# A change to a kernel

A Trainium2 kernel in Tile for eight cores. Each change is traced through the code before it is run; then its result is given, and at the end why.

## The inputs

From the reference program:

~~~python
D_MODEL = 2048
BATCH = 1
SEQ = 256
DEPTH = 2
CHUNK = 64
Q_BLOCK = 128
SB_HEADS = 6
SB_HEAD_DIM = 128
SB_WIDTH = SB_HEADS * SB_HEAD_DIM
SSM_WIDTH = D_MODEL // 4
SSM_GROUP = 16
SSM_GROUPS = SSM_WIDTH // SSM_GROUP
SSM_STATE = 64
DSA_HEADS = 6
DSA_HEAD_DIM = 128
DSA_WIDTH = DSA_HEADS * DSA_HEAD_DIM
IDX_HEADS = 16
IDX_DIM = 64
DSA_MAX_TOPK = 256
REL_BUCKETS = 32
REL_MAX_DIST = 128
D_MIX = SB_WIDTH + SSM_WIDTH + DSA_WIDTH
D_FF = 5504
CONV_WIDTH = 3
N_MOD = 6
LN_EPS = 1e-5
DEEPNORM_ALPHA = (2 * DEPTH) ** 0.25
DEEPNORM_BETA = (8 * DEPTH) ** -0.25
IN_SIZES = (SB_WIDTH, SB_WIDTH, SB_WIDTH, SSM_WIDTH, DSA_WIDTH, DSA_WIDTH, DSA_WIDTH,
            IDX_HEADS * IDX_DIM, IDX_DIM, IDX_HEADS)
IN_COLS = sum(IN_SIZES)
IN_SPLIT_POINTS = tuple(int(s) for s in np.cumsum(IN_SIZES)[:-1])
kernel_name = "hybrid_sb_s5_dsa_deepnorm_adaln_trunk"
~~~

The reference program's inputs, by name, type and shape, before any split over the cores:

~~~text
x: bfloat16 [1, 256, 2048]
c: bfloat16 [1, 2048]
w_ada: bfloat16 [2, 2048, 12288]
b_ada: bfloat16 [2, 12288]
w_in: bfloat16 [2, 2048, 6224]
w_out: bfloat16 [2, 2048, 2048]
ssm_a_re: bfloat16 [2, 32, 64]
ssm_a_im: bfloat16 [2, 32, 64]
ssm_log_dt: bfloat16 [2, 32]
ssm_b_re: bfloat16 [2, 32, 64, 16]
ssm_b_im: bfloat16 [2, 32, 64, 16]
ssm_c_re: bfloat16 [2, 32, 16, 64]
ssm_c_im: bfloat16 [2, 32, 16, 64]
ssm_d: bfloat16 [2, 32, 16]
w_glu: bfloat16 [2, 512, 512]
b_glu: bfloat16 [2, 512]
rel_bias: bfloat16 [32, 6]
ln1_g: bfloat16 [2, 2048]
ln1_b: bfloat16 [2, 2048]
w_up: bfloat16 [2, 2048, 11008]
conv_w: bfloat16 [2, 3, 11008]
conv_b: bfloat16 [2, 11008]
w_down: bfloat16 [2, 5504, 2048]
ln2_g: bfloat16 [2, 2048]
ln2_b: bfloat16 [2, 2048]
~~~

## The kernel

This version passes the check below. Parts that the changes do not touch are left out, as marked.

~~~python
import math
from itertools import islice
import ml_dtypes
import numpy as np
import concourse.bass as bass
from concourse import mybir
BF = mybir.dt.bfloat16
F32 = mybir.dt.float32
AF = mybir.ActivationFunctionType
OP = mybir.AluOpType
AX = mybir.AxisListType
SYNC = mybir.DependencyInfo(mybir.DependencyClass.Sync, mybir.DependencyReason.DATA)
P = 128
T = 256
D = 2048
KT = 16
NFF = 688
NEG = -1e30
ALPHA = 4.0 ** 0.25
SC = 128 ** -0.5
EPS = 1e-5
MAGIC = 12582912.0
CORE = ("core_a", "core_b", "hbm")
GROUPS = [list(range(8))]
Q_OFF = dict(sbq=0, sbk=768, sbv=1536, ssm=2304, dq=2816, dk=3584, dv=4352, iq=5120, ik=6144, iw=6208)
# ... lines 26 to 39 left out
def _bucket(rel):
    n = abs(rel)
    b = n if n < 8 else 8 + sum(n >= x for x in (12, 16, 23, 32, 46, 64, 91))
    return b + (16 if rel > 0 else 0)
def _consts():
    i = np.arange(P)
    ident = np.eye(P, dtype=np.float32)
# ... lines 47 to 51 left out
    onehot = np.zeros((P, 512), np.float32)
# ... lines 53 to 56 left out
    tau = np.tile(np.arange(T, dtype=np.float32)[None], (P, 1))
# ... lines 58 to 69 left out
    own = np.zeros((8, P, P), np.float32)
    pc = np.zeros((8, P, 513), np.float32)
# ... lines 72 to 80 left out
def kernel(tc, ins, outs):
    nc = tc.nc
    pe, dve, act, pool, sp = nc.tensor, nc.vector, nc.scalar, nc.gpsimd, nc.sync
    pid = nc.partition_id()
# ... lines 85 to 87 left out
    own_d = nc.inline_tensor(own_np, "cst_own")
    pc_d = nc.inline_tensor(pc_np, "cst_pc")
    def within(v, hi):
        return nc.s_assert_within(v, 0, hi, skip_runtime_bounds_check_because="the core index is in range(8)")
    head = within(pid - (pid >= 6) - (pid >= 7) * (pid - 6), 5)
    isx = pid >= 6
    bias_scr = nc.dram_tensor("bias_scr", [P, 511], BF)
    def coll(out, in_, stream, **pat):
        with tc.collective(replica_groups=GROUPS, shared_outs=[out], sems=1, stream=stream) as cc:
            inc = cc.remote_dma_broadcast_einops(out, in_, remote_sem=cc.sems[0], **pat)
            cc.wait_inc(cc.sems[0], inc, acquire=[out])
# ... lines 99 to 103 left out
        nc.allow_non_contiguous_dma(reason="small parameter loads"),
    ):
        def psum(shape=(P, 512), dtype=F32, tag="mm", name="psmm"):
            return psp.tile(list(shape), dtype, tag=tag, bufs=4 if tag == "mm" else 2, name=name)
        def ptr(shape, dtype=BF):
            return psp.tile(list(shape), dtype, tag="tr", bufs=2, name="pstr")
        def tt(o, a, b, op, eng=dve):
            eng.tensor_tensor(o, a, b, op)
        c16 = cst.tile([16, 128], BF, name="c16")
        sp.dma_start(out=c16[:], in_=ins["c"][0].rearrange("(k p) -> k p", p=128))
        rbc = cst.tile([32, 1], BF, name="rbc")
        pool.dma_start(out=rbc[:], in_=ins["rel_bias"][:, bass.ds(head, 1)])
        pc = cst.tile([P, 513], F32, name="pc")
        own = cst.tile([P, P], BF, name="own")
        cb = cst.tile([P, 1280], BF, name="cb")
        act.dma_start(out=cb[:], in_=cb_d[:, :])
        barow = cst.tile([12, 256], BF, name="barow")
        act.dma_start(out=barow[:], in_=ins["b_ada"][:, :].rearrange("l (m f) -> (l m) f", m=6)[:, bass.ds(pid * 256, 256)])
        ident, negu, negones = cb[:, 0:128], cb[:, 128:256], cb[:, 256:384]
        sbneg, onehot = cb[:, 384:768], cb[0:32, 768:1279]
        NB = 12
        chain = []
        def wdma(out, in_):
            i = sp.dma_start(out=out, in_=in_)
            if len(chain) >= 3:
                tc.add_manual_dep(i.ins, chain[-3].ins.name, SYNC, reason="bounded weight prefetch")
            chain.append(i)
        def cols(dst, src, off, n):
            parts = 2 if n >= 128 else 1
            kk = KT // parts
            for h in range(parts):
                wdma(dst[:, h * kk:(h + 1) * kk, :], src[h * kk * P:(h + 1) * kk * P, bass.ds(off, n)].rearrange("(k p) f -> p k f", p=P))
        def ld_ada(t, l, m):
            cols(t[:, :, 0:256], ins["w_ada"][l], pid * 256 + m * D, 256)
        def ld_win0(t, l):
            cols(t[:, :, 0:64], ins["w_in"][l], pid * 64 + Q_OFF["ssm"], 64)
            cols(t[:, :, 64:128], ins["w_in"][l], Q_OFF["ik"], 64)
        def ld_winq(t, l, half):
            for j, nm in enumerate((("dq", "dk"), ("sbq", "sbk"))[half]):
                base = Q_OFF[nm]
                off = pid * 128 + base + isx * (Q_OFF["iq"] + 128 * (2 * half + j) - base - 768) + (pid >= 7) * 384
                cols(t[:, :, 128 * j:128 * j + 128], ins["w_in"][l], within(off, 6208 - 128), 128)
        def ld_winv(t, l):
            cols(t[:, :, 0:128], ins["w_in"][l], head * 128 + Q_OFF["sbv"], 128)
            cols(t[:, :, 128:256], ins["w_in"][l], head * 128 + Q_OFF["dv"], 128)
            cols(t[:, :, 256:272], ins["w_in"][l], Q_OFF["iw"], 16)
        def ld_wout(t, l, i):
            f = t[:].rearrange("p k f -> p (k f)")
            if i == 0:
                wdma(out=f[:, 0:D], in_=ins["w_out"][l, bass.ds(head * 128, 128), :])
                wdma(out=f[:, D:2 * D], in_=ins["w_out"][l, bass.ds(head * 128 + 1280, 128), :])
            else:
                wdma(out=f[0:64, 0:D], in_=ins["w_out"][l, bass.ds(pid * 64 + 768, 64), :])
        def ld_wup(t, l, i):
            src = ins["w_up"][l]
            if i < 4:
                cols(t[:, :, 0:256], src, pid * NFF + (i // 2) * 256 + (i % 2) * 5504, 256)
            elif i == 4:
                cols(t[:, :, 0:128], src, pid * NFF + 512, 128)
                cols(t[:, :, 128:256], src, pid * NFF + 512 + 5504, 128)
            else:
                cols(t[:, :, 0:48], src, pid * NFF + 640, 48)
                cols(t[:, :, 48:112], src, pid * NFF + 6128, 64)
        def ld_wdn(t, l, i):
            f = t[:].rearrange("p k f -> p (k f)")
            src = ins["w_down"][l]
            for j in range(2):
                k = 2 * i + j
                n = P if k < 5 else 48
                wdma(out=f[0:n, j * D:(j + 1) * D], in_=src[k * P:k * P + n, :])
        stream = []
        for l in range(2):
            if l == 0:
                stream += [(("ada", 0, m), ld_ada, (0, m)) for m in (0, 1)]
            stream += [(("win", l, 0), ld_win0, (l,)), (("win", l, 1), ld_winq, (l, 0)), (("win", l, 2), ld_winq, (l, 1)), (("win", l, 3), ld_winv, (l,))]
            stream += [(("ada", l, m), ld_ada, (l, m)) for m in (2, 3, 4, 5)]
            stream += [(("wout", l, i), ld_wout, (l, i)) for i in range(2)]
            if l == 0:
                stream += [(("ada", 1, m), ld_ada, (1, m)) for m in (0, 1)]
            stream += [(("wup", l, i), ld_wup, (l, i)) for i in range(6)]
            stream += [(("wdn", l, i), ld_wdn, (l, i)) for i in range(3)]
        W = {}
        pos = dict(next=0, done=0)
        def fill(limit=99):
            while pos["next"] < min(len(stream), pos["done"] + NB, limit):
                key, fn, args = stream[pos["next"]]
                W[key] = wp.tile([P, KT, 272], BF, tag="w", bufs=NB, name="w_" + "_".join(map(str, key)))
                fn(W[key], *args)
                pos["next"] += 1
        def done(*key):
            assert stream[pos["done"]][0] == key, (stream[pos["done"]][0], key)
            pos["done"] += 1
            fill()
        fill(2)
        xin = [wk.tile([P, D], BF, tag=f"recv{m}", name=f"xin{m}") for m in range(2)]
        for m in range(2):
            wdma(xin[m][:], ins["x"][0, m * P:(m + 1) * P, :])
        fill()
        cf = cst.tile([P, 572], F32, name="cf")
        act.dma_start(out=cf[:], in_=cf_d[:, :])
        identf, bo, tau, sel16 = cf[:, 0:128], cf[:, 128:256], cf[:, 256:512], cf[:, 512:528]
        hmask, bmb, bmc = cf[:, 528:560].rearrange("p (r h) -> p r h", r=2), cf[:, 560:568], cf[0:64, 568:572]
        lnrow = cst.tile([P, P], BF, name="lnrow")
        for t, nm in enumerate(("ln1_g", "ln1_b", "ln2_g", "ln2_b")):
            pool.dma_start(out=lnrow[t * 32:(t + 1) * 32, :], in_=ins[nm][:, :].rearrange("l (k p) -> (l k) p", p=P))
        a_re = cst.tile([P, 4], BF, name="a_re")
        a_im = cst.tile([P, 4], BF, name="a_im")
        ldt = cst.tile([P, 4], BF, name="ldt")
        pool.dma_start(out=a_re[:], in_=ins["ssm_a_re"].rearrange("l (i g) p -> (g p) (l i)", i=2))
        pool.dma_start(out=a_im[:], in_=ins["ssm_a_im"].rearrange("l (i g) p -> (g p) (l i)", i=2))
        for g in range(2):
            src = ins["ssm_log_dt"]
            pool.dma_start(
                out=ldt[64 * g:64 * g + 64, :],
                in_=src[:, :].rearrange("l (i g) -> g (l i)", g=2)[g:g + 1, :].to_broadcast([64, 4]),
            )
        b_re = cst.tile([P, 4, 16], BF, name="b_re")
        b_im = cst.tile([P, 4, 16], BF, name="b_im")
        pool.dma_start(out=b_re[:], in_=ins["ssm_b_re"].rearrange("l (i g) p h -> (g p) (l i) h", i=2))
        pool.dma_start(out=b_im[:], in_=ins["ssm_b_im"].rearrange("l (i g) p h -> (g p) (l i) h", i=2))
        c_re = cst.tile([64, 2, 64], BF, name="c_re")
        c_im = cst.tile([64, 2, 64], BF, name="c_im")
        pool.dma_start(out=c_re[:], in_=ins["ssm_c_re"].rearrange("l g h p -> (g h) l p"))
        pool.dma_start(out=c_im[:], in_=ins["ssm_c_im"].rearrange("l g h p -> (g h) l p"))
        dskb = cst.tile([64, 4], BF, name="dskb")
        pool.dma_start(out=dskb[:, 0:2], in_=ins["ssm_d"].rearrange("l g h -> (g h) l"))
        pool.dma_start(out=dskb[:, 2:4], in_=ins["b_glu"].rearrange("l f -> f l"))
        pool.dma_start(out=pc[:], in_=pc_d[bass.ds(pid, 1), :, :].rearrange("o p f -> (o p) f"))
        flag, adm = pc[:, 0:1], pc[0:16, 1:513].rearrange("p (m t) -> p m t", m=2)
        pool.dma_start(out=own[:], in_=own_d[bass.ds(pid, 1), :, :].rearrange("o p f -> (o p) f"))
        wglu = cst.tile([64, 2, 8, 64], BF, name="wglu")
        for l in range(2):
            pool.dma_start(out=wglu[:, l], in_=ins["w_glu"][l].rearrange("(r p) f -> p r f", p=64))
        eps_t = cst.tile([P, 1], F32, name="eps_t")
        dve.memset(eps_t[:], EPS)
        mhalf = cst.tile([P, 1], F32, name="mhalf")
        dve.memset(mhalf[:], -0.5)
        cwT = []
        for l in range(2):
            cw = wk.tile([4, 11 * P], BF, tag="hT", name=f"cw{l}")
            dve.memset(cw[:], 0.0)
            for dst, off, n in ((0, 0, 640), (640, 5504, 640), (1280, 640, 48), (1344, 6144, 48)):
                pool.dma_start(out=cw[0:3, dst:dst + n], in_=ins["conv_w"][l][:, bass.ds(pid * NFF + off, n)])
                pool.dma_start(out=cw[3:4, dst:dst + n], in_=ins["conv_b"][l:l + 1, bass.ds(pid * NFF + off, n)])
            cwT.append(cw)
        condp = ptr([P, KT])
        pe.transpose(condp[:], c16[:], ident[0:16, 0:16])
        cond = cst.tile([P, KT], BF, name="cond")
        csg = cst.tile([P, KT], F32, name="csg")
        act.activation(csg[:], condp[:], AF.Tanh, scale=0.5)
        dve.scalar_tensor_tensor(csg[:], csg[:], 1.0, condp[:], OP.add, OP.mult)
        dve.tensor_scalar(cond[:], csg[:], 0.5, None, OP.mult)
        bap = ptr([P, 2, 12])
        for j in range(2):
            pe.transpose(bap[:, j, :], barow[:, j * P:(j + 1) * P], ident[0:12, 0:12])
        ba = cst.tile([P, 2, 12], F32, name="ba")
        dve.tensor_copy(ba[:], bap[:])
        lnp = ptr([P, P])
        pe.transpose(lnp[:], lnrow[:], ident)
        lnT = cst.tile([P, 4, 2, KT], F32, name="lnT")
        dve.tensor_copy(lnT[:].rearrange("p t l k -> p (t l k)"), lnp[:])
        modn = {l: cst.tile([P, 6, KT], F32, name=f"modn{l}") for l in range(2)}
        def ada(l, ms, stream):
            n = len(ms)
            ps = ptr([P, n * 2], F32)
            for i, m in enumerate(ms):
                w = W["ada", l, m]
                for j in range(2):
                    for k in range(KT):
                        pe.matmul(ps[:, 2 * i + j:2 * i + j + 1], lhsT=w[:, k, j * P:(j + 1) * P], rhs=cond[:, k:k + 1],
                                  start=(k == 0), stop=(k == KT - 1))
                done("ada", l, m)
            loc = cst.tile([P, n, 2], F32, name=f"mloc{l}{ms[0]}")
            dve.tensor_tensor(
                loc[:], ps[:].rearrange("p (m j) -> p m j", j=2),
                ba[:, :, l * 6 + ms[0]:l * 6 + ms[0] + n].rearrange("p j m -> p m j"), OP.add)
            allm = cst.tile([P, 8, n * 2], F32, name=f"mall{l}{ms[0]}")
            coll(allm[:], loc[:].rearrange("p m j -> p (m j)"), stream, repeat="R p f -> S p R f")
            for i, m in enumerate(ms):
                dve.tensor_scalar(
                    modn[l][:, m, :].rearrange("p (r j) -> p r j", j=2), allm[:, :, 2 * i:2 * i + 2],
                    0.0 if m in (0, 3) else 1.0, None, OP.add)
        ada(0, [0, 1], "ada")
        u0 = [wk.tile([P, KT, P], BF, tag=f"ug{m}", name=f"u0{m}") for m in range(2)]
        xT = [wk.tile([P, KT, P], BF, tag=f"part{m}", name=f"xT{m}") for m in range(2)]
        for m in range(2):
            for k in range(0, KT, 4):
                tp = ptr([P, 4, P])
                for j in range(4):
                    pe.transpose(tp[:, j, :], xin[m][:, (k + j) * P:(k + j + 1) * P], ident)
                if k % 8:
                    act.copy(xT[m][:, k:k + 4, :], tp[:])
                else:
                    dve.tensor_copy(xT[m][:, k:k + 4, :], tp[:])
        for m in range(2):
            for k in range(KT):
                if k % 4 == 3:
                    act.activation(u0[m][:, k, :], xT[m][:, k, :], AF.Identity, scale=modn[0][:, 1, k:k + 1], bias=modn[0][:, 0, k:k + 1])
                else:
                    dve.tensor_scalar(u0[m][:, k, :], xT[m][:, k, :], modn[0][:, 1, k:k + 1], modn[0][:, 0, k:k + 1], OP.mult, OP.add)
        def ct(name, shape=(P, 4)):
            return cst.tile(list(shape), F32, name=name)
        dt = ct("s_dt")
        act.activation(dt[:], ldt[:], AF.Exp)
        dtar, mag, th = ct("s_dtar"), ct("s_mag"), ct("s_th")
        tt(dtar[:], dt[:], a_re[:], OP.mult)
        act.activation(mag[:], dtar[:], AF.Exp)
        tt(th[:], dt[:], a_im[:], OP.mult)
        dve.tensor_scalar(th[:], th[:], 1.0 / (2 * math.pi), None, OP.mult)
        cosT = cst.tile([P, 4, T], BF, name="cosT")
        sinT = cst.tile([P, 4, T], BF, name="sinT")
        ab_re, ab_im = ct("s_abre"), ct("s_abim")
        TWO_PI = 6.2831845
        for li in range(4):
            ph = wk.tile([P, T], F32, tag=f"r{li % 2}", name="ph")
            dve.tensor_scalar(ph[:], tau, th[:, li:li + 1], None, OP.mult)
            for dst, one, shift in ((sinT, ab_im, 0.0), (cosT, ab_re, 0.25)):
                src = ph
                if shift:
                    src = wk.tile([P, T], F32, tag=f"sq{li % 2}", name="ph2")
                    dve.tensor_scalar(src[:], ph[:], shift, None, OP.add)
                rn = wk.tile([P, T], F32, tag=f"rl{li % 2}", name="rn")
                dve.tensor_scalar(rn[:], src[:], MAGIC, MAGIC, OP.add, OP.subtract)
                tt(rn[:], src[:], rn[:], OP.subtract)
                act.activation(dst[:, li, :], rn[:], AF.Sin, scale=TWO_PI)
                act.activation(one[:, li:li + 1], rn[:, 1:2], AF.Sin, scale=TWO_PI)
        tt(ab_re[:], ab_re[:], mag[:], OP.mult)
# ... lines 331 to 345 left out
        bb = [cst.tile([P, 4, 16], F32, name=f"bb{r}") for r in range(2)]
        t16 = cst.tile([P, 4, 16], F32, name="t16")
        fr_b = f_re[:].unsqueeze(2).to_broadcast([P, 4, 16])
        fi_b = f_im[:].unsqueeze(2).to_broadcast([P, 4, 16])
        tt(bb[0][:], b_re[:], fr_b, OP.mult)
        tt(t16[:], b_im[:], fi_b, OP.mult)
        tt(bb[0][:], bb[0][:], t16[:], OP.subtract)
        tt(bb[1][:], b_im[:], fr_b, OP.mult)
        tt(t16[:], b_re[:], fi_b, OP.mult)
        tt(bb[1][:], bb[1][:], t16[:], OP.add)
        bbT = cst.tile([64, 2, 2, 2, P], BF, name="bbT")
        cT = cst.tile([P, 2, 2, 3, 64], BF, name="cT")
        for l in range(2):
            pb = ptr([64, 4, P])
            for r in range(2):
                bm = wk.tile([P, 2, 4, 16], BF, tag="bm", bufs=2, name="bm")
                for i in range(2):
                    tt(bm[:, i], bb[r][:, 2 * l + i, :].unsqueeze(1).to_broadcast([P, 4, 16]),
                       bmb[:, 4 * i:4 * i + 4].unsqueeze(2).to_broadcast([P, 4, 16]), OP.mult)
                    pe.transpose(pb[:, 2 * r + i, :], bm[:, i].rearrange("p g h -> p (g h)"), ident)
            dve.tensor_copy(bbT[:, l].rearrange("p r i f -> p (r i) f"), pb[:])
            pcx = ptr([P, 4, 64])
            for r, csrc in enumerate((c_re, c_im)):
                cm = wk.tile([64, 4, 64], BF, tag="cm", bufs=2, name="cm")
                tt(cm[:], csrc[:, l, :].unsqueeze(1).to_broadcast([64, 4, 64]),
                   bmc.unsqueeze(2).to_broadcast([64, 4, 64]), OP.mult)
                for i in range(2):
                    pe.transpose(pcx[:, 2 * r + i, :], cm[:, 2 * i:2 * i + 2, :].rearrange("p h f -> p (h f)"), ident[0:64, 0:64])
            dve.tensor_copy(cT[:, l, :, 0, :], pcx[:, 0:2, :])
            dve.tensor_scalar(cT[:, l, :, 1, :], pcx[:, 0:2, :], -1.0, None, OP.mult)
            dve.tensor_scalar(cT[:, l, :, 2, :], pcx[:, 2:4, :], -1.0, None, OP.mult)
        dsk = cst.tile([64, 4], F32, name="dsk")
        dve.tensor_copy(dsk[:, 0:2], dskb[:, 0:2])
        dve.tensor_scalar(dsk[:, 2:4], dskb[:, 2:4], 0.5, None, OP.mult)
        magt = []
        for l in range(2):
            mt = cst.tile([P, 2, P], F32, name=f"magt{l}")
            for i in range(2):
                pool.memset(mt[:, i, 0:1], 0.0)
                pool.tensor_scalar(mt[:, i, 1:P], tau[:, 1:P], 0.0, mag[:, 2 * l + i:2 * l + i + 1], OP.mult, OP.add)
            magt.append(mt)
        rb32 = cst.tile([32, P], BF, name="rb32")
        dve.tensor_copy(rb32[:], rbc[:].to_broadcast([32, P]))
        bvp = psum()
        pe.matmul(bvp[:, 0:511], lhsT=rb32[:], rhs=onehot, start=True, stop=True)
        bv = wk.tile([P, 512], BF, tag="r0", name="bv")[:, 0:511]
        dve.tensor_copy(bv[:], bvp[:, 0:511])
        pool.dma_start(out=bias_scr[:, :], in_=bv[:])
        rbias = cst.tile([P, 2, T], BF, name="rbias")
        for qb in range(2):
            pool.dma_start(out=rbias[:, qb, :], in_=bass.AP(bias_scr, 255 - 128 * qb, [[510, P], [1, T]]))
        for l in range(2):
            pt = ptr([P, 11, 4])
            for i in range(11):
                pe.transpose(pt[:, i, :], cwT[l][:, i * P:(i + 1) * P], ident[0:4, 0:4])
            ctile = cst.tile([P, 11, 4], F32, name=f"cwT{l}")
            dve.tensor_copy(ctile[:], pt[:])
            dve.tensor_scalar(ctile[:, 5:10], ctile[:, 5:10], 0.5, None, OP.mult)
            dve.tensor_scalar(ctile[64:112, 10], ctile[64:112, 10], 0.5, None, OP.mult)
            cwT[l] = ctile
        class U0:
            def __init__(self, t):
                self.t = t
            def natural(self, m):
                pass
            def rhs(self, k):
                return self.t[:, k, :]
            lhs = rhs
        class UG:
            def __init__(self, t):
                self.t = t
            def rhs(self, k):
                return self.t[:, :, (k % 2) * 8 + k // 2, :]
            def natural(self, m):
                self.n = wk.tile([P, KT, 8, 16], BF, tag=f"part{m}", name="unat")
                dve.tensor_copy(self.n[:].rearrange("p k r a -> p r k a"), self.t[:])
            def lhs(self, k):
                return self.n[:, (k % 2) * 8 + k // 2].rearrange("p r a -> p (r a)")
        def ln_rows(nm, l):
            t = cst.tile([P, T], BF, name=f"{nm}_{l}r")
            pool.dma_start(out=t[:], in_=bass.AP(ins[nm], l * D, [[T, 8], [0, 16], [1, T]]))
            return t
        xob = wk.tile([P, 2, T], BF, tag="az", name="xob")
        xv = ins["x"][0].rearrange("(m t) (q f) -> q m t f", m=2, q=8)
        for m in range(2):
            pool.dma_start(out=xob[:, m, :], in_=xv[:, m, bass.ds(pid * 16, 16), :])
        xa = []
        for m in range(2):
            t = wk.tile([P, T], F32, tag=f"xa{m}", bufs=2, name=f"xa{m}")
            dve.tensor_copy(t[:], xob[:, m, :])
            xa.append(t)
        def gate_rows(l, mod, name):
            g = wk.tile([P, 2, 8, 16], F32, tag="gexp", name="gexp")
            dve.tensor_copy(g[:], modn[l][:, mod, :].rearrange("p (q j) -> p j q", j=2).unsqueeze(3).to_broadcast([P, 2, 8, 16]))
            ps = psum([P, T])
            for j in range(2):
                pe.matmul(ps[:, j * P:(j + 1) * P], lhsT=g[:, j].rearrange("p q t -> p (q t)"), rhs=identf,
                          start=(j == 0), stop=(j == 1), skip_group_check=True)
            t = wk.tile([P, T], F32, tag=name, name=name)
            act.copy(t[:], ps[:])
            return t
        def mod_scale(l, sc_m, sh_m, gsl, bsl, name):
            s = wk.tile([P, KT], F32, tag="ms", bufs=2, name=f"s{name}")
            t = wk.tile([P, KT], F32, tag="mt", bufs=2, name=f"t{name}")
            sv = s[:].rearrange("p (j q) -> p j q", j=2)
            tv = t[:].rearrange("p (j q) -> p j q", j=2)
            nat = lambda ap: ap.rearrange("p (q j) -> p j q", j=2)
            sc, sh = nat(modn[l][:, sc_m, :]), nat(modn[l][:, sh_m, :])
            dve.tensor_tensor(sv, nat(gsl), sc, OP.mult)
            dve.tensor_tensor(tv, nat(bsl), sc, OP.mult)
            dve.tensor_tensor(tv, tv, sh, OP.add)
            return s, t
        mm = lambda o, a, b, st, sp_: pe.matmul(o, lhsT=a, rhs=b, start=st, stop=sp_, skip_group_check=True)
        W2 = lambda key, l, i, c0, n: W[key, l, i // 2][:].rearrange("p k f -> p (k f)")[:, (i % 2) * D + c0:(i % 2) * D + c0 + n]
        def proj(m, lhs_list, w, box):
            part = wk.tile([P, 8, T], BF, tag=f"part{m}", name=f"part{m}")
            n = len(lhs_list)
            pss = [psum() for _ in range(4)]
            for i, (lf, kk) in enumerate(lhs_list):
                if i < n - 2:
                    for q in range(4):
                        pe.matmul(pss[q][:], lhsT=lf, rhs=w(i, q * 512, 512)[0:kk, :], start=(i == 0), stop=False)
                    yield
            for q in range(4):
                for i in (n - 2, n - 1):
                    lf, kk = lhs_list[i]
                    pe.matmul(pss[q][:], lhsT=lf, rhs=w(i, q * 512, 512)[0:kk, :], start=(i == 0), stop=(i == n - 1))
                dst = part[:, 2 * q:2 * q + 2, :].rearrange("p b f -> p (b f)")
                if q % 2:
                    act.copy(dst, pss[q][:])
                else:
                    dve.tensor_copy(dst, pss[q][:])
            yield
            recv = wk.tile([P, 8, T], BF, tag=f"recv{m}", name=f"recv{m}")
            coll(recv[:], part[:], f"rs{m}", rearrange="R (S a) b c -> S (b a) R c")
            box["recv"] = recv
            yield
        def norm(m, box, gate, xa_m, s_t, t_t, grow, brow, last):
            recv = box["recv"]
            r = wk.tile([P, T], F32, tag=f"r{m}", name="r")
            st = wk.tile([P, 2], F32, tag="st", bufs=2, name="st")
            ps = psum([P, T])
            for R in range(8):
                pe.matmul(ps[:], lhsT=ident, rhs=recv[:, R, :], start=(R == 0), stop=(R == 7))
            dve.tensor_tensor(r[:], ps[:], gate[:], OP.mult)
            dve.scalar_tensor_tensor(r[:], xa_m[:], ALPHA, r[:], OP.mult, OP.add, accum_out=st[:, 0:1])
            sq = wk.tile([P, T], F32, tag=f"sq{m}", name="sq")
# ... lines 493 to 496 left out
            sm = wk.tile([P, 4], F32, tag="sm", bufs=2, name="sm")
# ... lines 498 to 501 left out
            if not last:
                nb = wk.tile([P, T], BF, tag=f"nb{m}", name="nb")
# ... lines 504 to 508 left out
                um = wk.tile([P, KT, 16], F32, tag=f"sq{m}", name="um")
                tt(um[:], tp[:].rearrange("p j (q t) -> p (j q) t", q=8), s_t[:].unsqueeze(2).to_broadcast([P, KT, 16]), OP.mult)
                ub = wk.tile([P, KT, 16], BF, tag=f"ub{m}", name="ub")
                tt(ub[:], um[:], t_t[:].unsqueeze(2).to_broadcast([P, KT, 16]), OP.add)
                ug = wk.tile([P, 8, KT, 16], BF, tag=f"ug{m}", name="ug")
# ... lines 514 to 516 left out
                nx = wk.tile([P, T], F32, tag=f"xa{m}", bufs=2, name="xa")
# ... lines 518 to 523 left out
            nf = wk.tile([P, T], F32, tag=f"sq{m}", name="nf")
            dve.tensor_scalar(nf[:], r[:], sm[:, 0:1], sm[:, 3:4], OP.subtract, OP.mult)
            tt(nf[:], nf[:], grow[:], OP.mult)
            yo = wk.tile([P, T], BF, tag=f"nb{m}", name="yo")
            tt(yo[:], nf[:], brow[:], OP.add)
            fin = wk.tile([P, 8, T], BF, tag=f"ug{m}", name="fin")
# ... lines 530 to 535 left out
        def step(g, n=1):
            for _ in range(n):
                next(g, None)
        def fin(*gs):
            gs = list(gs)
            while gs:
                for g in list(gs):
                    try:
                        next(g)
                    except StopIteration:
                        gs.remove(g)
        order = tc.manual_schedule(engines={mybir.EngineType.PE})
        order.__enter__()
        U = [U0(u0[0]), U0(u0[1])]
        prev = None
        for l in range(2):
            rows = allrows[l]
            us = wk.tile([64, T], BF, name="us")
            kx = wk.tile([P, T], BF, name="kx")
            tb = wk.tile([P, 4, T], BF, name="tb")
            vn = wk.tile([P, 2, 256], BF, name="vn")
            iw = wk.tile([P, 2, 16], BF, name="iw")
            sbo = wk.tile([P, T], BF, name="sbo")
            dso = wk.tile([P, T], BF, name="dso")
            so = wk.tile([64, T], BF, name="so")
            carry = []
            st8 = [dict(), dict()]
            def qblocks(m):
# ... lines 564 to 570 left out
                qs = wk.tile([P, 8, 4, 16], BF, tag="qs", bufs=2, name="qs")
                dve.tensor_copy(qs[:, :, 0:2], pb[:, 0:2].rearrange("p b (s a) -> p s b a", a=16))
                act.copy(qs[:, :, 2:4], pb[:, 2:4].rearrange("p b (s a) -> p s b a", a=16))
                qr = wk.tile([P, 8, 64], BF, tag="qr", bufs=2, name="qr")
# ... lines 575 to 579 left out
            def keys(m):
                p5 = psum([P, P])
                for k in range(KT):
                    pe.matmul(p5[:], lhsT=W["win", l, 0][:, k, 0:128], rhs=U[m].rhs(k), start=(k == 0), stop=(k == KT - 1))
                act.copy(us[:, hf(m)], p5[0:64, :])
                act.copy(kx[64:128, hf(m)], p5[64:128, :])
                dve.tensor_copy(kx[0:64, hf(m)], p5[64:128, :])
                yield
            def values(m):
                U[m].natural(m)
                pv = psum([P, 272])
                for k in range(KT):
                    pe.matmul(pv[:], lhsT=U[m].lhs(k), rhs=W["win", l, 3][:, k, :], start=(k == 0), stop=(k == KT - 1))
                act.copy(iw[:, m, :], pv[:, 256:272])
                act.copy(vn[:, m, :], pv[:, 0:256])
                yield
            def scores(m):
# ... lines 597 to 599 left out
                wm = wk.tile([P, 2, 16], F32, tag="wm", bufs=2, name="wm")
                tt(wm[:], hmask, pw[:].unsqueeze(1).to_broadcast([P, 2, 16]), OP.mult)
                wsel = wk.tile([P, 2], F32, tag="wsel", bufs=2, name="wsel")
                dve.reduce_sum(wsel[:], wm[:], AX.X)
                selw = wk.tile([P, 2, 16], F32, tag="selw", bufs=2, name="selw")
# ... lines 605 to 607 left out
                for par in range(2):
# ... lines 609 to 612 left out
                    t = wk.tile([P, n], F32, tag=f"rl{par}", name="rl")
# ... lines 614 to 622 left out
                work = wk.tile([16, n], F32, tag="work", name="work")
                tt(work[:], sc_ps[:], adm[:, m, 0:n], OP.add)
                yield
                for _ in range(8):
                    m8 = wk.tile([16, 8], F32, tag="m8", bufs=2, name="m8")
# ... lines 628 to 630 left out
                nm = wk.tile([16, n], BF, tag="nm", name="nm")
                dve.tensor_scalar(nm[:], work[:], -2.5e38, NEG, OP.is_gt, OP.mult)
                nmask = wk.tile([P, n], BF, tag=f"nmask{m}", name="nmask")
# ... lines 634 to 636 left out
            def ssm(m):
# ... lines 638 to 641 left out
                bu = wk.tile([P, 2, 2, P], BF, tag="bu", name="bu")
# ... lines 643 to 645 left out
                st_ = lambda nm: wk.tile([P, 2, P], BF, tag=nm, name=nm)
# ... lines 647 to 653 left out
                g = [wk.tile([P, 2, P], BF, tag=f"sg{r}", bufs=2, name="sg") for r in range(2)]
                for r, x in enumerate((x1, x3)):
                    if m:
                        c = wk.tile([P, 2], F32, tag="sc", bufs=2, name="sc")
# ... lines 658 to 673 left out
                ys = wk.tile([64, P], F32, tag="ys", name="ys")
                dve.scalar_tensor_tensor(ys[:], us[:, hf(m)], dsk[:, l:l + 1], yp[:], OP.mult, OP.add)
                y2 = wk.tile([64, P], F32, tag="y2", name="y2")
# ... lines 677 to 683 left out
                yg = wk.tile([64, P], BF, tag="yg", bufs=2, name="yg")
                tt(yg[:], y2[:], ys[:], OP.mult)
                yall = wk.tile([64, 8, P], BF, tag="yall", bufs=2, name="yall")
# ... lines 687 to 691 left out
                sg = wk.tile([64, P], F32, tag="y2", name="sgl")
# ... lines 693 to 696 left out
            def stick(m):
                n = P * (m + 1)
                sbq, sbk = tb[:, 2, hf(m)], tb[:, 3, :]
                z = psum([P, n], tag="at")
                for kb in range(m + 1):
                    mm(z[:, hf(kb)], sbk[:, hf(kb)], sbq, kb == 0, False)
                mm(z[:], ident, sbneg[:, 0:128] if m == 0 else sbneg[:, 128:384], False, True)
                az = wk.tile([P, n], F32, tag="az", name="az")
                act.activation(az[:], z[:], AF.Abs)
                act.activation(az[:], az[:], AF.Exp, scale=-1.0)
                act.activation(az[:], az[:], AF.Ln, bias=1.0)
                spl = wk.tile([P, n], BF, tag="spl", name="spl")
# ... lines 709 to 711 left out
                if m:
                    mm(z[:, 0:128], negones, spl[:, 128:256], False, True)
                wt = wk.tile([P, n], BF, tag="wt", name="wt")
                act.activation(wt[:], z[:], AF.Exp)
                yield
                osb = psum([P, P])
                for kb in range(m + 1):
                    mm(osb[:], vn[:, kb, 0:128], wt[:, hf(kb)], kb == 0, kb == m)
                act.activation(sbo[:, hf(m)], osb[:], AF.Identity, scale=flag)
                yield
            def sparse(m):
                n = P * (m + 1)
                dq, dk = tb[:, 0, hf(m)], tb[:, 1, 0:n]
                lg = psum([P, n], tag="at")
                mm(lg[:], dq, dk, True, False)
                mm(lg[:], ident, rbias[:, m, 0:n], False, False)
                mm(lg[:], ident, st8[m]["nmask"][:], False, True)
                sx = wk.tile([P, 4], F32, tag="sx", bufs=2, name="sx")
                dve.reduce_max(sx[:, 0:1], lg[:], AX.X, negate=True)
                pn = wk.tile([P, n], BF, tag="pn", name="pn")
                act.activation(pn[:], lg[:], AF.Exp, bias=sx[:, 0:1], accum_out=sx[:, 1:2])
                dve.reciprocal(sx[:, 2:3], sx[:, 1:2])
                dve.tensor_scalar(pn[:], pn[:], sx[:, 2:3], flag, OP.mult, OP.mult)
                yield
                pT = ptr([P, n])
                for kb in range(m + 1):
                    pe.transpose(pT[:, hf(kb)], pn[:, hf(kb)], ident)
                pts = wk.tile([P, n], BF, tag="pts", name="pts")
                dve.tensor_copy(pts[:], pT[:])
                yield
                od = psum([P, P])
                for kb in range(m + 1):
                    mm(od[:], vn[:, kb, 128:256], pts[:, hf(kb)], kb == 0, kb == m)
                act.copy(dso[:, hf(m)], od[:])
                yield
            def outp(m, box):
                lst = [(sbo[:, hf(m)], P), (so[:, hf(m)], 64), (dso[:, hf(m)], P)]
                return proj(m, lst, lambda i, c0, n: W2("wout", l, (0, 2, 1)[i], c0, n), box)
            hT = wk.tile([P, 6, T], BF, tag="hT", name="hT")
            tails = wk.tile([P, 11, 2], F32, tag="tails", name="tails")
            dve.memset(tails[:], 0.0)
            cw = cwT[l]
            def up(m, UF):
                def conv(key, col, i, np_):
                    ps = psum([P, P + 2])
                    for k in range(KT):
                        pe.matmul(ps[0:np_, 2:P + 2], lhsT=W["wup", l, key][:, k, col:col + np_], rhs=UF.rhs(k), start=(k == 0), stop=(k == KT - 1))
                    dve.tensor_copy(ps[0:np_, 0:2], tails[0:np_, i, :])
                    dst = wk.tile([P, P], F32, tag="cv", bufs=4, name="cv")
                    w = lambda j: cw[0:np_, i, j:j + 1]
                    act.activation(dst[0:np_, :], ps[0:np_, 2:P + 2], AF.Identity, scale=w(2), bias=w(3))
                    dve.scalar_tensor_tensor(dst[0:np_, :], ps[0:np_, 1:P + 1], w(1), dst[0:np_, :], OP.mult, OP.add)
                    dve.scalar_tensor_tensor(dst[0:np_, :], ps[0:np_, 0:P], w(0), dst[0:np_, :], OP.mult, OP.add)
                    if m == 0:
                        act.copy(tails[0:np_, i, :], ps[0:np_, P:P + 2])
                    return dst
                for i in (5, 0, 1, 2, 3, 4):
                    np_ = P if i < 5 else 48
                    if i < 4:
                        cg = conv(2 * (i // 2), P * (i % 2), i, P)
                        cv = conv(2 * (i // 2) + 1, P * (i % 2), 5 + i, P)
                    elif i == 4:
                        cg, cv = conv(4, 0, 4, P), conv(4, P, 9, P)
                    else:
                        cg = conv(5, 0, 10, 112)
                        cv = wk.tile([P, P], F32, tag="cv", bufs=4, name="cvl")
                        dve.tensor_copy(cv[0:48, :], cg[64:112, :])
                    sg = wk.tile([P, P], F32, tag="sgf", bufs=2, name="sgf")
                    act.activation(sg[0:np_, :], cg[0:np_, :], AF.Tanh, scale=0.5)
                    dve.scalar_tensor_tensor(sg[0:np_, :], sg[0:np_, :], 1.0, cg[0:np_, :], OP.add, OP.mult)
                    tt(hT[0:np_, i, hf(m)], sg[0:np_, :], cv[0:np_, :], OP.mult)
                    yield
            def down(m, box):
                ks = (5, 0, 1, 2, 3, 4)
                lst = [(hT[0:(P if i < 5 else 48), i, hf(m)], P if i < 5 else 48) for i in ks]
                return proj(m, lst, lambda i, c0, n: W2("wdn", l, ks[i], c0, n), box)
            q = [qblocks(m) for m in range(2)]
            ix = [scores(m) for m in range(2)]
            sm_ = [ssm(m) for m in range(2)]
            sb = [stick(m) for m in range(2)]
            ds = [sparse(m) for m in range(2)]
            if l == 0:
                for b in range(2):
                    for m in range(2):
                        step(q[m], 2)
                fin(keys(0))
                fin(keys(1))
                step(sm_[0], 4)
                fin(values(0))
                step(ix[0])
                fin(values(1))
                step(ix[0])
                step(sb[0])
                step(sm_[1], 1)
                fin(ix[0], islice(sm_[0], 4))
                step(ix[1], 2)
                step(sb[0], 2)
                step(sm_[1], 4)
            else:
                step(q[0], 2)
                step(prev)
                step(q[0])
                step(prev)
                step(q[0])
                fin(keys(0))
# ... lines 817 to 819 left out
                fin(values(0))
                step(sm_[0], 4)
                step(sb[0])
                step(ix[0], 4)
                fin(q[1])
                fin(islice(ix[0], 2), islice(sm_[0], 3))
                fin(keys(1))
                fin(ix[0])
                step(sm_[1], 4)
                fin(values(1))
                step(sb[0], 2)
                step(sm_[0])
                step(ix[1], 2)
            for i in range(4):
                done("win", l, i)
            if l == 1:
                ada(l, [2, 3, 4, 5], "ada")
            fin(islice(ix[1], 2), islice(sm_[1], 3))
            step(sb[1])
            fin(islice(ix[1], 1), sm_[0])
            fin(islice(ix[1], 3), ds[0])
            box1 = [dict(act=True), {}]
            box2 = [{}, {}]
            fin(outp(0, box1[0]))
            step(sb[1], 2)
            fin(ix[1])
            if l == 0:
                ada(l, [2, 3, 4, 5], "ada")
            gate_m = gate_rows(l, 2, "gate_m")
            gate_f = gate_rows(l, 5, "gate_f")
            s1, t1 = mod_scale(l, 4, 3, lnT[:, 0, l, :], lnT[:, 1, l, :], "f")
            ln1 = [norm(m, box1[m], gate_m, xa[m], s1, t1, rows["ln1_g"], rows["ln1_b"], False) for m in range(2)]
            fin(ln1[0])
            fin(sm_[1])
            fin(ds[1])
            fin(outp(1, box1[1]))
            done("wout", l, 0)
# ... lines 857 to 867 left out
            if l == 0:
                ada(1, [0, 1], "ada")
                s2, t2 = mod_scale(1, 1, 0, lnT[:, 2, 0, :], lnT[:, 3, 0, :], "m")
            else:
                s2 = t2 = None
# ... lines 873 to 886 left out
            if l == 0:
                U = [box2[0]["u"], None]
# ... lines 889 to 894 left out
~~~

## The check

Each version is built for the chip and then run in the instruction-level simulator with its race detector on. The run must end, and the outputs must be finite and agree with the reference within bounds. A version can fail by a data race, a semaphore race, a deadlock, NaN or inf, wrong values, a read of memory that it has not written, or a refusal by the build. The simulator fills memory that was never written with NaN and refuses most reads of bytes that still belong to an earlier tile. Tile gives a tile its slot at its first write; tiles of one tag take their slots in the order in which the code first writes them, while other ready work may be reordered; a deadlock over slots is found when the kernel is built.

## Change 1, to the kernel above

~~~diff
--- before.py
+++ after.py
@@ -203,9 +203,6 @@
         act.dma_start(out=cf[:], in_=cf_d[:, :])
         identf, bo, tau, sel16 = cf[:, 0:128], cf[:, 128:256], cf[:, 256:512], cf[:, 512:528]
         hmask, bmb, bmc = cf[:, 528:560].rearrange("p (r h) -> p r h", r=2), cf[:, 560:568], cf[0:64, 568:572]
-        lnrow = cst.tile([P, P], BF, name="lnrow")
-        for t, nm in enumerate(("ln1_g", "ln1_b", "ln2_g", "ln2_b")):
-            pool.dma_start(out=lnrow[t * 32:(t + 1) * 32, :], in_=ins[nm][:, :].rearrange("l (k p) -> (l k) p", p=P))
         a_re = cst.tile([P, 4], BF, name="a_re")
         a_im = cst.tile([P, 4], BF, name="a_im")
         ldt = cst.tile([P, 4], BF, name="ldt")
@@ -225,27 +222,10 @@
         c_im = cst.tile([64, 2, 64], BF, name="c_im")
         pool.dma_start(out=c_re[:], in_=ins["ssm_c_re"].rearrange("l g h p -> (g h) l p"))
         pool.dma_start(out=c_im[:], in_=ins["ssm_c_im"].rearrange("l g h p -> (g h) l p"))
-        dskb = cst.tile([64, 4], BF, name="dskb")
-        pool.dma_start(out=dskb[:, 0:2], in_=ins["ssm_d"].rearrange("l g h -> (g h) l"))
-        pool.dma_start(out=dskb[:, 2:4], in_=ins["b_glu"].rearrange("l f -> f l"))
-        pool.dma_start(out=pc[:], in_=pc_d[bass.ds(pid, 1), :, :].rearrange("o p f -> (o p) f"))
-        flag, adm = pc[:, 0:1], pc[0:16, 1:513].rearrange("p (m t) -> p m t", m=2)
-        pool.dma_start(out=own[:], in_=own_d[bass.ds(pid, 1), :, :].rearrange("o p f -> (o p) f"))
-        wglu = cst.tile([64, 2, 8, 64], BF, name="wglu")
-        for l in range(2):
-            pool.dma_start(out=wglu[:, l], in_=ins["w_glu"][l].rearrange("(r p) f -> p r f", p=64))
         eps_t = cst.tile([P, 1], F32, name="eps_t")
         dve.memset(eps_t[:], EPS)
         mhalf = cst.tile([P, 1], F32, name="mhalf")
         dve.memset(mhalf[:], -0.5)
-        cwT = []
-        for l in range(2):
-            cw = wk.tile([4, 11 * P], BF, tag="hT", name=f"cw{l}")
-            dve.memset(cw[:], 0.0)
-            for dst, off, n in ((0, 0, 640), (640, 5504, 640), (1280, 640, 48), (1344, 6144, 48)):
-                pool.dma_start(out=cw[0:3, dst:dst + n], in_=ins["conv_w"][l][:, bass.ds(pid * NFF + off, n)])
-                pool.dma_start(out=cw[3:4, dst:dst + n], in_=ins["conv_b"][l:l + 1, bass.ds(pid * NFF + off, n)])
-            cwT.append(cw)
         condp = ptr([P, KT])
         pe.transpose(condp[:], c16[:], ident[0:16, 0:16])
         cond = cst.tile([P, KT], BF, name="cond")
@@ -258,10 +238,6 @@
             pe.transpose(bap[:, j, :], barow[:, j * P:(j + 1) * P], ident[0:12, 0:12])
         ba = cst.tile([P, 2, 12], F32, name="ba")
         dve.tensor_copy(ba[:], bap[:])
-        lnp = ptr([P, P])
-        pe.transpose(lnp[:], lnrow[:], ident)
-        lnT = cst.tile([P, 4, 2, KT], F32, name="lnT")
-        dve.tensor_copy(lnT[:].rearrange("p t l k -> p (t l k)"), lnp[:])
         modn = {l: cst.tile([P, 6, KT], F32, name=f"modn{l}") for l in range(2)}
         def ada(l, ms, stream):
             n = len(ms)
@@ -280,10 +256,11 @@
             allm = cst.tile([P, 8, n * 2], F32, name=f"mall{l}{ms[0]}")
             coll(allm[:], loc[:].rearrange("p m j -> p (m j)"), stream, repeat="R p f -> S p R f")
             for i, m in enumerate(ms):
-                dve.tensor_scalar(
+                last = dve.tensor_scalar(
                     modn[l][:, m, :].rearrange("p (r j) -> p r j", j=2), allm[:, :, 2 * i:2 * i + 2],
                     0.0 if m in (0, 3) else 1.0, None, OP.add)
-        ada(0, [0, 1], "ada")
+            return last
+        gate0 = ada(0, [0, 1], "ada")
         u0 = [wk.tile([P, KT, P], BF, tag=f"ug{m}", name=f"u0{m}") for m in range(2)]
         xT = [wk.tile([P, KT, P], BF, tag=f"part{m}", name=f"xT{m}") for m in range(2)]
         for m in range(2):
@@ -301,6 +278,29 @@
                     act.activation(u0[m][:, k, :], xT[m][:, k, :], AF.Identity, scale=modn[0][:, 1, k:k + 1], bias=modn[0][:, 0, k:k + 1])
                 else:
                     dve.tensor_scalar(u0[m][:, k, :], xT[m][:, k, :], modn[0][:, 1, k:k + 1], modn[0][:, 0, k:k + 1], OP.mult, OP.add)
+        def late(eng, out, in_):
+            i = eng.dma_start(out=out, in_=in_)
+            tc.add_manual_dep(i.ins, gate0.ins.name, SYNC, reason="small loads behind the first exchange")
+        dskb = cst.tile([64, 4], BF, name="dskb")
+        late(pool, dskb[:, 0:2], ins["ssm_d"].rearrange("l g h -> (g h) l"))
+        late(pool, dskb[:, 2:4], ins["b_glu"].rearrange("l f -> f l"))
+        late(pool, pc[:], pc_d[bass.ds(pid, 1), :, :].rearrange("o p f -> (o p) f"))
+        flag, adm = pc[:, 0:1], pc[0:16, 1:513].rearrange("p (m t) -> p m t", m=2)
+        late(pool, own[:], own_d[bass.ds(pid, 1), :, :].rearrange("o p f -> (o p) f"))
+        wglu = cst.tile([64, 2, 8, 64], BF, name="wglu")
+        for l in range(2):
+            late(pool, wglu[:, l], ins["w_glu"][l].rearrange("(r p) f -> p r f", p=64))
+        lnrow = cst.tile([P, P], BF, name="lnrow")
+        for t, nm in enumerate(("ln1_g", "ln1_b", "ln2_g", "ln2_b")):
+            late(pool, lnrow[t * 32:(t + 1) * 32, :], ins[nm][:, :].rearrange("l (k p) -> (l k) p", p=P))
+        cwT = []
+        for l in range(2):
+            cw = wk.tile([4, 11 * P], BF, tag=f"recv{l}", name=f"cw{l}")
+            dve.memset(cw[:, 1328:1408], 0.0)
+            for dst, off, n in ((0, 0, 640), (640, 5504, 640), (1280, 640, 48), (1344, 6144, 48)):
+                late(pool, cw[0:3, dst:dst + n], ins["conv_w"][l][:, bass.ds(pid * NFF + off, n)])
+                late(pool, cw[3:4, dst:dst + n], ins["conv_b"][l:l + 1, bass.ds(pid * NFF + off, n)])
+            cwT.append(cw)
         def ct(name, shape=(P, 4)):
             return cst.tile(list(shape), F32, name=name)
         dt = ct("s_dt")
@@ -355,7 +355,7 @@
         tt(bb[1][:], bb[1][:], t16[:], OP.add)
         bbT = cst.tile([64, 2, 2, 2, P], BF, name="bbT")
         cT = cst.tile([P, 2, 2, 3, 64], BF, name="cT")
-        for l in range(2):
+        def ssm_setup(l):
             pb = ptr([64, 4, P])
             for r in range(2):
                 bm = wk.tile([P, 2, 4, 16], BF, tag="bm", bufs=2, name="bm")
@@ -384,17 +384,18 @@
                 pool.memset(mt[:, i, 0:1], 0.0)
                 pool.tensor_scalar(mt[:, i, 1:P], tau[:, 1:P], 0.0, mag[:, 2 * l + i:2 * l + i + 1], OP.mult, OP.add)
             magt.append(mt)
-        rb32 = cst.tile([32, P], BF, name="rb32")
-        dve.tensor_copy(rb32[:], rbc[:].to_broadcast([32, P]))
-        bvp = psum()
-        pe.matmul(bvp[:, 0:511], lhsT=rb32[:], rhs=onehot, start=True, stop=True)
-        bv = wk.tile([P, 512], BF, tag="r0", name="bv")[:, 0:511]
-        dve.tensor_copy(bv[:], bvp[:, 0:511])
-        pool.dma_start(out=bias_scr[:, :], in_=bv[:])
         rbias = cst.tile([P, 2, T], BF, name="rbias")
-        for qb in range(2):
-            pool.dma_start(out=rbias[:, qb, :], in_=bass.AP(bias_scr, 255 - 128 * qb, [[510, P], [1, T]]))
-        for l in range(2):
+        def bias_setup():
+            rb32 = cst.tile([32, P], BF, name="rb32")
+            dve.tensor_copy(rb32[:], rbc[:].to_broadcast([32, P]))
+            bvp = psum()
+            pe.matmul(bvp[:, 0:511], lhsT=rb32[:], rhs=onehot, start=True, stop=True)
+            bv = wk.tile([P, 512], BF, tag="r0", name="bv")[:, 0:511]
+            dve.tensor_copy(bv[:], bvp[:, 0:511])
+            pool.dma_start(out=bias_scr[:, :], in_=bv[:])
+            for qb in range(2):
+                pool.dma_start(out=rbias[:, qb, :], in_=bass.AP(bias_scr, 255 - 128 * qb, [[510, P], [1, T]]))
+        def conv_setup(l):
             pt = ptr([P, 11, 4])
             for i in range(11):
                 pe.transpose(pt[:, i, :], cwT[l][:, i * P:(i + 1) * P], ident[0:4, 0:4])
@@ -403,6 +404,11 @@
             dve.tensor_scalar(ctile[:, 5:10], ctile[:, 5:10], 0.5, None, OP.mult)
             dve.tensor_scalar(ctile[64:112, 10], ctile[64:112, 10], 0.5, None, OP.mult)
             cwT[l] = ctile
+        lnT = cst.tile([P, 4, 2, KT], F32, name="lnT")
+        def ln_setup():
+            lnp = ptr([P, P])
+            pe.transpose(lnp[:], lnrow[:], ident)
+            dve.tensor_copy(lnT[:].rearrange("p t l k -> p (t l k)"), lnp[:])
         class U0:
             def __init__(self, t):
                 self.t = t
@@ -423,12 +429,12 @@
                 return self.n[:, (k % 2) * 8 + k // 2].rearrange("p r a -> p (r a)")
         def ln_rows(nm, l):
             t = cst.tile([P, T], BF, name=f"{nm}_{l}r")
-            pool.dma_start(out=t[:], in_=bass.AP(ins[nm], l * D, [[T, 8], [0, 16], [1, T]]))
+            late(pool, t[:], bass.AP(ins[nm], l * D, [[T, 8], [0, 16], [1, T]]))
             return t
         xob = wk.tile([P, 2, T], BF, tag="az", name="xob")
         xv = ins["x"][0].rearrange("(m t) (q f) -> q m t f", m=2, q=8)
         for m in range(2):
-            pool.dma_start(out=xob[:, m, :], in_=xv[:, m, bass.ds(pid * 16, 16), :])
+            late(pool, xob[:, m, :], xv[:, m, bass.ds(pid * 16, 16), :])
         xa = []
         for m in range(2):
             t = wk.tile([P, T], F32, tag=f"xa{m}", bufs=2, name=f"xa{m}")
@@ -750,7 +756,6 @@
             hT = wk.tile([P, 6, T], BF, tag="hT", name="hT")
             tails = wk.tile([P, 11, 2], F32, tag="tails", name="tails")
             dve.memset(tails[:], 0.0)
-            cw = cwT[l]
             def up(m, UF):
                 def conv(key, col, i, np_):
                     ps = psum([P, P + 2])
@@ -758,7 +763,7 @@
                         pe.matmul(ps[0:np_, 2:P + 2], lhsT=W["wup", l, key][:, k, col:col + np_], rhs=UF.rhs(k), start=(k == 0), stop=(k == KT - 1))
                     dve.tensor_copy(ps[0:np_, 0:2], tails[0:np_, i, :])
                     dst = wk.tile([P, P], F32, tag="cv", bufs=4, name="cv")
-                    w = lambda j: cw[0:np_, i, j:j + 1]
+                    w = lambda j: cwT[l][0:np_, i, j:j + 1]
                     act.activation(dst[0:np_, :], ps[0:np_, 2:P + 2], AF.Identity, scale=w(2), bias=w(3))
                     dve.scalar_tensor_tensor(dst[0:np_, :], ps[0:np_, 1:P + 1], w(1), dst[0:np_, :], OP.mult, OP.add)
                     dve.scalar_tensor_tensor(dst[0:np_, :], ps[0:np_, 0:P], w(0), dst[0:np_, :], OP.mult, OP.add)
@@ -794,19 +799,25 @@
                 for b in range(2):
                     for m in range(2):
                         step(q[m], 2)
+                ssm_setup(0)
                 fin(keys(0))
                 fin(keys(1))
                 step(sm_[0], 4)
+                bias_setup()
                 fin(values(0))
                 step(ix[0])
                 fin(values(1))
                 step(ix[0])
                 step(sb[0])
                 step(sm_[1], 1)
-                fin(ix[0], islice(sm_[0], 4))
+                fin(ix[0], islice(sm_[0], 3))
                 step(ix[1], 2)
                 step(sb[0], 2)
                 step(sm_[1], 4)
+                ln_setup()
+                conv_setup(0)
+                conv_setup(1)
+                ssm_setup(1)
             else:
                 step(q[0], 2)
                 step(prev)
~~~

### Trace

1. The hunks in order.
- Hunk 1: the `lnrow` loads are removed from the early part.
- Hunk 2: the loads of `dskb`, `pc`, `own`, `wglu` and the `cw` block (tag `hT`) are removed from the early part.
- Hunk 3: the `lnp` transpose and the `lnT` copy are removed.
- Hunk 4: `ada` returns `last`; `gate0 = ada(0, [0, 1], "ada")`.
- Hunk 5: `late` is added; the removed loads return through it; `cw` moves to tags `recv0`/`recv1` with a partial memset.
- Hunk 6: the loop filling `bbT`, `cT` becomes `ssm_setup(l)`.
- Hunk 7: bias work becomes `bias_setup()`, conv transposes become `conv_setup(l)`.
- Hunk 8: `lnT` is declared, with `ln_setup()`.
- Hunk 9: `ln_rows` and `xob` use `late`.
- Hunks 10 and 11: `cw = cwT[l]` goes; `w` reads `cwT[l]` directly.
- Hunk 12: the setups are called in the layer-0 schedule; `islice(sm_[0], 4)` becomes 3.

2. Loads moved out of the early part: does anything read them before their new place? `lnrow` is read only by `lnp`, now in `ln_setup`. `dskb` is read by `dsk`, which the code writes after the late loads. `flag` and `adm` are still bound before any generator body runs: they are used in `stick`, `sparse` and `scores`, which are lazy. The left-out lines 331 to 345 follow the new place as well. `pc` and `own` tiles were already made near the top. Every name is bound before its first printed reader.

3. `last` and the manual edge. For `ms = [0, 1]` the loop runs i=0 and i=1; `last` is the i=1 operation on the vector engine. `tc.add_manual_dep(i.ins, gate0.ins.name, SYNC, ...)` has the same argument order as in `wdma`: the later instruction first, the earlier by name. Does an edge from a pool DMA to `gate0` close a cycle? `gate0` needs `allm`, hence the exchange, hence `loc`, the `ada` matmuls, `cond`, `c16`, `barow`, `ba`. None of these is loaded through `late`: `c16` is on `sp`, `barow` and `cb` on `act`. The weights W["ada",0,0] and W["ada",0,1] come through `wdma`. So the edge points backward only. If the exchange is triggered on the pool queue, it is an ancestor of the late loads, so any schedule that keeps dependencies puts it first.

4. The partial memset of `cw`. The tile is [4, 1408]. The DMA pieces cover 0..640, 640..1280, 1280..1328 and 1344..1392, each for rows 0:3 and 3:4. The gaps are 1328..1344 and 1392..1408. `dve.memset(cw[:, 1328:1408], 0.0)` covers both, starts at partition 0, and overlaps only the piece 1344..1392, which is written afterwards in code; the overlap gives a write-after-write edge. Transpose i=0 reads 0..128, i=5 reads 640..768, i=10 reads 1280..1408: all written.

5. Tag `recv0`. First writes in order: `xin[0]`, then `cw` for l=0, then the `recv` of `proj`. Sizes per partition: 4096, 2816 and 4096 bytes, so no growth. `xin[0]` is last read by the sixteen transposes of the xT loop, which precede `cw` in code. `cw` is last read by `conv_setup(0)`. The first `recv0` write is the exchange in `fin(outp(0, box1[0]))`, after the layer-0 branch. So the slot passes xin, cw, recv without a backward wait. Tag `recv1` does the same, with `outp(1, box1[1])` later still. Could a remote core write `recv0` while `cw` still lives? `coll` names the tile in `shared_outs`, and Tile's collectives carry ready signals that peers wait for; the earlier occupant `xin` needed the same handover. Tag `hT` merely loses two early tenants.

6. `ssm_setup`. The loop body keeps its indentation and ends with the third `cT` write; `dsk` stays outside. `bm`, `pb`, `pcx` and `cm` are local; `l` is the parameter. `ssm_setup(0)` runs before `step(sm_[0], 4)`, the first resume of an `ssm` generator in layer 0. It writes `bbT[:, 0]` and `cT[:, 0]`. `ssm_setup(1)` runs at the end of the layer-0 branch; layer 1 first resumes its `ssm` generators in the `else` branch. Dependencies are tracked by access, so the layer halves do not mix.

7. PSUM for the moved setups. Since they now lie inside the ordered PE region, could a suspended generator hold both `tr` slots? Each setup writes a `ptr` tile and copies it out in the same call: `pb` then `pcx`, `lnp`, `pt`. In `sparse`, `pT` is also copied before its yield. `bvp` takes one of four `mm` slots and is copied out at once, just before `values(0)` takes one for `pv`; wherever `pv` finds a slot, `bvp` can use it first. What `scores` and `ssm` hold across yields lies partly in left-out lines, and no printed line shows two held `tr` tiles. No printed cycle appears.

8. `bias_setup`. `bv` uses tag `r0`: earlier `ph` tiles are finished setup work, and the later `r` of `norm(0)` comes after `outp(0)`. The chain `bvp`, `bv`, `bias_scr`, `rbias` is unchanged inside. `rbias` is read in `sparse`, first resumed by `fin(islice(ix[1], 3), ds[0])`, after `bias_setup()`. The DRAM write and read are Tile-tracked on `bias_scr`, as DRAM tensor accesses. The Trainium skill warns that two DMAs on one queue are not ordered by the queue; the tracked dependency gives the semaphore wait.

9. `conv_setup` and `w`. `cwT[l] = ctile` assigns an item of the list, so no name is rebound. `w = lambda j: cwT[l][...]` looks up `l` late. Can a layer-0 `up` run when `l` is 1? The same body reads `W["wup", l, key]` late, and its old `cw` was itself a cell rebound in each layer. Between the start of the layer-1 body and the old rebinding, only definitions run. The lookup therefore agrees at every call. In layer 0 both `conv_setup` calls precede any `up` printed use, so `ctile` with shape [P, 11, 4], not the raw `cw`, is found.

10. `lnT`. The first reader is `mod_scale(l, 4, 3, lnT[:, 0, l, :], ...)`, after `ln_setup()` in layer 0. The transpose is bf16 in, bf16 out, 128 by 128; legal as before.

11. `islice(sm_[0], 3)`. Resumes of `sm_[0]` before the setups go from 8 to 7, while `sm_[1]` gets 1+4=5 and then 3 more, reaching 8 before `fin(islice(ix[1], 1), sm_[0])` finishes `sm_[0]`. Does m=1 overtake something it needs? The carry from m=0 must exist before `sm_[1]` advances; layer 1 already takes `sm_[1]` to 4 with `sm_[0]` at 7, which passes. `yg` and `yall` have two slots. `y2` and `sgl` share a tag, but first writes follow code order whichever m comes first. `so[:, hf(0)]` must be ready for `outp(0)`: `sm_[0]` is run to its end before it. All cores run the same order, so any exchange order stays common. The exact yields are left out; nothing printed breaks.

12. `xob` under tag `az`: its copies into `xa` precede the first `az` of `stick` in code, and 1024 bytes equal the m=1 `az`. The late edge only delays it.

13. Weighing: no step ended in a fault. The riskiest new access is `cw` in `recv0`/`recv1`, closed by `conv_setup(0)` and `conv_setup(1)` standing before `fin(outp(0, box1[0]))`, with the memset of 1328:1408 covering the gaps. Residual risk lies in PSUM tiles held across unseen yields and in the reordered `sm_` steps. The forecast is a pass.

Verdict before the run: it passes the check (chance of passing: 83 in 100).

### Result

The version passed the check.

## Why change 1 passed

A near version deadlocked:

~~~text
concourse.bass_interp.DeadlockException: Deadlock detected!
Tile cw1_392 (needed by I-393, InstMemset from kernel.py::299) is waiting for a slot of tag 'hT' of pool 'work' (bufs=1); all of that tag's slots are held by cw0_382.
Tile tails_2311 (needed by I-2312, InstMemset from kernel.py::758) is waiting for a slot of tag 'tails' (without tag= or offset=, a tile's tag is its name) of pool 'work' (bufs=1); all of that tag's slots are held by tails_551.
[cut]
~~~

From that version to this one:

~~~diff
--- before.py
+++ after.py
@@ -296,5 +296,5 @@
         cwT = []
         for l in range(2):
-            cw = wk.tile([4, 11 * P], BF, tag="hT", name=f"cw{l}")
+            cw = wk.tile([4, 11 * P], BF, tag=f"recv{l}", name=f"cw{l}")
             dve.memset(cw[:, 1328:1408], 0.0)
             for dst, off, n in ((0, 0, 640), (640, 5504, 640), (1280, 640, 48), (1344, 6144, 48)):
~~~

The easiest place to break was the slot of the raw `cw` tiles. Before the change both were made with `tag="hT"`, bufs=1 by the message, but the transposes of `cwT[0]` and `cwT[1]` stood in the set-up, ahead of the layer loop. `cw1` could take the slot once the l=0 transposes had read `cw0`.

Change 1 moves those transposes into `conv_setup(0)` and `conv_setup(1)`, late in the layer-0 branch and inside the manually ordered PE region. `cw0` therefore lives until then. With `tag="hT"`, `cw1`'s memset waits for that single slot. `conv_setup(0)`, whose transposes would free it, stands behind much other PE work, and slots of one tag are granted in code order. The message shows the wait: `cw1_392` waits while `hT` is held by `cw0_382`. Its second line, `tails_2311` behind `tails_551`, shows the layer-1 tile waiting for the layer-0 one, likely a consequence of the stall; the full cycle is cut off.

The line `tag=f"recv{l}"` gives each `cw` its own slot. There `xin[l]` dies at the xT transposes, which precede `cw` and need nothing from it. The next tenant, `recv` of `proj`, comes first in `fin(outp(0, box1[0]))`, after both `conv_setup` calls.

The trace in hindsight. The forecast was right. Step 5 decided it: `xin`, then `cw`, then `recv`, with sizes 4096, 2816 and 4096 bytes, which recount correctly. One remark is too broad: step 9 says that before the old rebinding in the layer-1 body "only definitions run", but tile calls and `dve.memset(tails[:], 0.0)` stand there too; none of them resumes a generator, so its conclusion holds. Step 5 only remarks that `hT` "merely loses two early tenants" and never tests what two long-lived `cw` tiles would do in that one slot, which is the danger the retag removes. The counts in step 11 (8 to 7; 5, then 8) agree with the printed steps. Steps 7 and 11 rested on left-out parts of `scores` and `ssm`; the pass settles that the moved set-ups find PSUM slots when the kernel is built and, for the simulator, that the shifted `sm_` steps hold. Nothing about a chip run is settled.

To carry over. When a move lengthens the life of tiles made in a loop under one single-slot tag, check that each tile's last reader can run before the next tile's first write, and check the new tag's earlier and later tenants the same way.
